# A change to a kernel

A Trainium2 kernel in Tile. Each change is traced through the code before it is run; then its result is given, and at the end why.

## The inputs

From the reference program:

~~~python
D_MODEL = 1024
BATCH = 1
SEQ = 256
DEPTH = 2
N_MIXERS = 2
N_RWKV_LAYERS = (DEPTH + 1) // 2
N_ATTN_LAYERS = DEPTH // 2
RMS_EPS = 1e-6
N_MOD = 6
RWKV_HEAD = 64
RWKV_HEADS = D_MODEL // RWKV_HEAD
D_DECAY_LORA = 64
D_AAA_LORA = 64
D_GATE_LORA = 128
RWKV_GN_EPS = 64e-5
N_DIRS = 2
N_SHIFT_MIX = 6
ATTN_GROUPS = ((128, 1), (512, 4), (2048, 16))
N_GROUPS = len(ATTN_GROUPS)
ATTN_HEADS = 8
ATTN_HEAD_DIM = D_MODEL // ATTN_HEADS
QKV_WIDTH = N_GROUPS * 3 * ATTN_HEADS * ATTN_HEAD_DIM
Q_BLOCK = 64
NEG_INF = -1e30
N_EXPERT_GROUPS = 4
EXPERTS_PER_GROUP = 8
TOP_K_INNER = 2
D_EXPERT = D_MODEL // 4
GRID_W = 64
CTX_LEN = 256
N_MIXERS_2 = 3
N_MOD_2 = 9
NORM_EPS = 1e-6
D_FF = 2816
FFT_GROUPS = 8
FFT_GROUP_W = D_MODEL // FFT_GROUPS
RET_HEADS = D_MODEL // 256
RET_DK = D_MODEL // RET_HEADS
RET_DV = 2 * RET_DK
RET_HK = RET_HEADS * RET_DK
RET_HV = RET_HEADS * RET_DV
RET_CHUNK = 128
ROPE_BASE = 10000.0
ROPE_FREQS = RET_DK // 4
S5_GROUP = 16
S5_STATE = 64
def setup_inputs(seed=0):
    out = dict(first_inputs(seed))
    for name, value in second_inputs(seed + 1).items():
        if name != "x":
            out[name + "_2"] = value
    return out
def setup_inputs(seed=0):
    import zlib
    import numpy as np
    out = dict(_drawn_inputs(seed))
    spreads = {}
    factors = {'norm_tm_g': 4.731,
     'rw_w1': 2.727,
     'rw_w2': 2.856,
     'rw_ln_w': 7.3,
     'rw_ln_b': 31.014,
     'moe_router_g_b': 34.595,
     'moe_router_e_b': 34.355,
     'final_g': 2.745,
     'norm_g_2': 5.314,
     'final_norm_g_2': 8.622,
     'norm_cm_g': 7.6}
    for name, (base, spread) in spreads.items():
        noise = np.random.default_rng([zlib.crc32(name.encode()), seed]).standard_normal(out[name].shape)
        drawn = base * np.exp(spread * noise) if base else spread * noise
        out[name] = jnp.asarray(drawn.astype(out[name].dtype))
    for name, factor in factors.items():
        out[name] = (out[name] * factor).astype(out[name].dtype)
    return out
~~~

## The kernel

This version passes the check below. Parts that the changes do not touch are left out, as marked.

~~~python
import math
from contextlib import ExitStack, contextmanager, nullcontext
import numpy as np
import concourse.bass as bass
from concourse import mybir
F32 = mybir.dt.float32
F32R = mybir.dt.float32r
I32 = mybir.dt.int32
AF = mybir.ActivationFunctionType
OP = mybir.AluOpType
AX = mybir.AxisListType
PSUM = bass.MemoryType.PSUM
P = 128
EPS = 1e-6
def f32(ap):
    return ap.bitcast(F32)
LOADED, STREAMED, NARROW = 16, 48, 8
class Pool:
    def __init__(self, pool, bufs, small):
        self.pool, self.bufs, self.small, self.sizes = pool, bufs, small, {}
    def tile(self, shape, dtype, name, bufs=None):
        n = math.prod(shape[1:])
        m = -(-n // 8) * 8 if self.small else -(-n // 64) * 64
        b = self.bufs if bufs is None else bufs
        if self.small and m >= 512 and name not in self.sizes:
            self.align()
        self.sizes[name] = max(self.sizes.get(name, 0), b * m)
        if n == m:
            return self.pool.tile(shape, dtype, name=name, bufs=b)
        t = self.pool.tile([P, m], dtype, name=name, bufs=b)[:, :n]
        if len(shape) > 2:
            axes = "abcdef"[:len(shape) - 1]
            t = t.rearrange(f"p ({' '.join(axes)}) -> p {' '.join(axes)}", **dict(zip(axes[1:], shape[2:])))
        return t
    def align(self):
        rest = -sum(self.sizes.values()) % 64
        if rest:
            self.tile([P, rest], F32, f"rest{len(self.sizes)}", 1)
@contextmanager
def sbuf(tc, name, bufs, small=False, side=None, **how):
    with tc.tile_pool(name=name, bufs=bufs, **how, **({"side": side} if side else {})) as p:
        q = Pool(p, bufs, small)
        yield q
        if not side:
            q.small = True
            q.align()
class Kern:
    def __init__(self, tc, ins, ctx):
        self.tc, self.nc, self.ins = tc, tc.nc, ins
        nc = self.nc
        ent = ctx.enter_context
        self.const = ent(sbuf(tc, reuse_waits="tile", name="const", small=True, bufs=1))
        self.raw = ent(sbuf(tc, reuse_waits="tile", name="raw", bufs=3))
        self.sm = ent(sbuf(tc, reuse_waits="tile", name="sm", small=True, bufs=2))
        self.nw = ent(sbuf(tc, reuse_waits="tile", name="nw", bufs=2))
        self.mp = ent(tc.tile_pool(reuse_waits="tile", name="mp", bufs=1, space=PSUM))
        self.const.pool.tile([P, 32], F32, name="first")
        self.ident = self.const.tile([P, P], F32, name="ident")
        nc.sync.dma_start(self.ident, ins["ident"])
# ... lines 60 to 65 stand in the diff
        return self.pv[:, o:o + n]
# ... lines 67 to 73 stand in the diff
            with self.tc.issue_after(self.last[1].ins):
                d = self.nc.sync.dma_start(t, src)
        else:
            d = self.nc.sync.dma_start(t, src)
        self.last = (self.nc.cur_bb, d)
        return t
    @contextmanager
    def space(self, kb):
        with sbuf(self.tc, reuse_waits="tile", name="space", bufs=1) as p:
            p.tile([P, kb * 256], F32, name="space")
            yield
    def load_ahead(self, slots):
        for s in slots:
            self.ahead[s] = self.slot(*s)
    @contextmanager
    def splitting(self, bufs=2):
        outer = self.spl
        with sbuf(self.tc, reuse_waits="tile", name="spl", bufs=bufs) as self.spl:
            yield
        self.spl = outer
    def split_slot(self, raw, pieces=4, at=LOADED):
        n = raw.shape[1]
        w = self.spl.tile([P, 2 * n + 64], F32R, name="w")
        wh, wl = w[:, at:at + n], w[:, at + n:at + 2 * n]
        for i in [j + h for h in range(pieces // 2) for j in range(0, pieces, pieces // 2)] or [0]:
            c = slice(i * n // pieces, (i + 1) * n // pieces)
            self.split_to(wh[:, c], wl[:, c], raw[:, c])
        return wh, wl
    def mm3(self, out, lh, ll, rh, rl, start, stop):
        mm = self.nc.tensor.matmul
        mm(out, lh, rh, start=start, stop=False)
        mm(out, lh, rl, start=False, stop=False)
        mm(out, ll, rh, start=False, stop=stop)
    def split_to(self, hi, lo, src):
        self.nc.scalar.copy(hi, src)
        self.nc.vector.tensor_sub(lo, src, f32(hi))
    def rsqrt_small(self, pool, src, scale, bias, n, name):
        nc = self.nc
        x = pool.tile([P, n], F32, name=name + "x")
        y = pool.tile([P, n], F32, name=name + "y")
        a = pool.tile([P, n], F32, name=name + "a")
        nc.vector.tensor_scalar(x, src, scale, bias, op0=OP.mult, op1=OP.add)
        self.newton(y, x, a)
        return y
    def newton(self, y, x, a):
        v = self.nc.vector
        v.tensor_scalar(y.bitcast(I32), x.bitcast(I32), -0.5, 1597463007.0, op0=OP.mult, op1=OP.add)
        for _ in range(3):
            v.tensor_mul(a, y, y)
            v.scalar_tensor_tensor(a, a, -0.5, x, op0=OP.mult, op1=OP.mult)
            i = v.scalar_tensor_tensor(y, a, 1.5, y, op0=OP.add, op1=OP.mult)
        return i
    def square_sums(self, ss, x, T, n=8, g=None, pool=None):
        nc = self.nc
        nt = T // P
        w = 512 // T
        acc = (pool or self.nw).tile([P, w, T], F32, name="acc", bufs=1)
        for k in range(0, n, w):
            sq = self.nw.tile([P, w, T], F32, name="sq") if k else acc
            if g is None:
                nc.scalar.activation(sq, x[:, k:k + w], AF.Square)
            else:
                for i in range(w):
                    nc.scalar.activation(sq[:, i], x[:, k + i], AF.Square, scale=g[:, k + i:k + i + 1])
            if k:
                nc.vector.tensor_add(acc, acc, sq)
        for t in range(nt):
            for i in range(w):
                nc.tensor.matmul(ss[:, :, t], acc[:, i, t * P:(t + 1) * P], self.ones[:, :2],
                                 start=(t == 0 and i == 0), stop=(t == nt - 1 and i == w - 1))
    def spread(self, rb, r, n):
        nc = self.nc
        dg = self.nw.tile([P, n, P], F32, name="sq")
        self.known = nc.vector.tensor_mul(dg, self.ident[:, None].to_broadcast([P, n, P]), r[:, :, None].to_broadcast([P, n, P]))
        nc.tensor.matmul(rb, self.ones, dg.rearrange("p t s -> p (t s)"), start=True, stop=True)
    def rms(self, pp, x, T, n=8, scale=1.0 / 1024, name="mps"):
        ss = pp.tile([P, 2, T // P], F32, name=name)
        self.square_sums(ss, x, T, n)
        return self.rsqrt_small(self.sm, ss[:, 0], scale, EPS, T // P, "rs")
    def rstd(self, pp, x, T, n=8, scale=1.0 / 1024, name="mps"):
# ... lines 154 to 157 left out
    def latenorm(self, pool, x, gs, sh, first=None):
# ... lines 159 to 162 left out
        if first is not None:
# ... lines 164 to 172 left out
    def laterstd(self, pool, x, first=None, rows=True):
        nc, sm = self.nc, self.sm
        n = 1 if first is None else 2
# ... lines 176 to 190 left out
        with self.tc.high_priority(offset=-400):
            for k in range(0 if first is None else 8):
                nc.vector.scalar_tensor_tensor(x[:, k], x[:, k], first[:, k:k + 1], ps[:, 0], op0=OP.mult, op1=OP.mult)
        return rb
    def modnorm(self, wp, x, T, mods, out_h=None, out_l=None, out_f=None, names=("nt", "nu"), pp=None, pname="mps", soon=0):
        nc = self.nc
        with self.tc.high_priority(offset=soon):
            rb = self.rstd(pp or self.mp, x, T, name=pname)
        for k in range(8):
            t = wp.tile([P, T], F32, name=names[0], bufs=2)
            nc.vector.tensor_mul(t, x[:, k], rb)
            u = out_f[:, k] if out_f is not None else wp.tile([P, T], F32, name=names[1], bufs=2)
# ... lines 203 to 208 left out
            if out_h is not None:
                nc.scalar.copy(out_h[:, k], u)
                (nc.gpsimd if k % 3 else nc.vector).tensor_sub(out_l[:, k], u, f32(out_h[:, k]))
    def ffn(self, x, T, mods, gates, s_in, s_out, first=None, pair=None, meanwhile=None):
        tc = self.tc
        with ExitStack() as ctx:
            rb = None
            ap = ctx.enter_context(sbuf(tc, reuse_waits="tile", name="ffa", bufs=1))
            ctx.enter_context(self.space(13 if T == 256 else 15))
            wp = ctx.enter_context(sbuf(tc, reuse_waits="tile", name="ffw", bufs=2))
            pp = ctx.enter_context(tc.tile_pool(reuse_waits="tile", name="ffp", bufs=2, space=PSUM))
# ... lines 220 to 225 left out
            for i, _ in enumerate(self.ffn_steps(x, T, uh, ul, gates, s_in, s_out, wp, pp, rb)):
# ... lines 227 to 229 left out
    def beside(self):
        with self.tc.tile_pool(reuse_waits="tile", name="fip", bufs=1, space=PSUM) as pp:
            self.banks = [(self.mp, "mps"), (pp, "fps")]
            yield
# ... lines 234 to 237 left out
    def narrow(self, raw, ps, nk, rh, rl):
        for n in range(2 * nk):
            if n % 4 == 0:
                wh, wl = self.split_slot(raw[:, n * P:(n + 4) * P], 1, NARROW)
# ... lines 242 to 247 left out
    def ffn_steps(self, x, T, uh, ul, gates, s_in, s_out, wp, pp, rb=None, narrow=False):
        nc = self.nc
        late = rb
        def hidden(j, i, hh, hl):
            nonlocal rb, late
            raw = self.slot(s_in, j * 2 + i)
            if narrow:
                ab = self.bank()
                pa, pb = ab[:, 0], ab[:, 1]
                self.narrow(raw, ab, 8, uh, ul)
            else:
                ab = pp.tile([P, 2, 512], F32, name="ab")
                pa, pb = ab[:, 0, :T], ab[:, 1, :T]
                wh, wl = self.split_slot(raw, at=LOADED if T == 256 else 0)
# ... lines 262 to 268 left out
            if late:
                rb, late = late(), None
            wq, names = (self.nw, ("sq", "sq")) if narrow else (wp, ("sg", "hf"))
            sg = wq.tile([P, T], F32, name=names[0])
            if rb is None:
# ... lines 274 to 285 left out
        def outward(j, hh, hl):
            raw = self.slot(s_out, j)
            if narrow:
                for m in range(0, 8, 2):
                    po = self.bank()
                    self.narrow(raw[:, m * 2 * P:(m * 2 + 4) * P], po, 2, hh, hl)
                    self.gated(x[:, m:m + 2], po, gates[0][:, m:m + 2])
                return
            outs.append((*self.split_slot(raw, at=LOADED if T == 256 else 0), hh, hl))
# ... lines 295 to 299 left out
            if j != 9:
                outs.clear()
# ... lines 302 to 335 left out
    K, M = w.shape
# ... lines 337 to 346 left out
def mods_prepare(K):
    nc = K.nc
    K.pv = K.const.tile([P, K.npv], F32, name="pv")
# ... lines 350 to 352 left out
    K.early = ExitStack()
    K.cst = K.early.enter_context(sbuf(K.tc, name="cs", bufs=1, side="right")).tile([P, 2, 8, 32], F32, name="cst")
# ... lines 355 to 358 left out
    K.mod1 = K.const.tile([P, 96], F32, name="mod1")
    K.mod2 = K.const.tile([P, 2, 144], F32, name="mod2")
def mods_block(K, stream, cb, which):
    for _ in mods_steps(K, stream, cb, which):
        pass
def mods_steps(K, stream, cb, which):
    nc = K.nc
    ps = K.mp.tile([P, 512], F32, name="mps")
    for k in range(8):
        raw = K.slot(stream, cb * 8 + k)
        for j in range(4):
            nc.tensor.matmul(ps[32 * j:32 * j + 32], K.cst[:, which, k], raw[:, j * 512:(j + 1) * 512],
# ... lines 371 to 387 left out
    K.nc.vector.scalar_tensor_tensor(t, sc, 1.0, g, op0=OP.add, op1=OP.mult)
# ... lines 389 to 393 left out
def attention(K, mx, pp, xn, s_qkv, fill):
# ... lines 395 to 397 left out
    with sbuf(tc, reuse_waits="tile", name="at1", bufs=1) as ap, sbuf(tc, name="at2", small=True, bufs=2) as wp:
# ... lines 399 to 402 left out
        for hp in range(4):
            qk = wp.tile([P, 12, 256], F32, name="qk")
            for s in range(6):
                with tc.issue_after(K.known.ins) if hp == 0 and s == 1 else nullcontext():
                    wh, wl = K.split_slot(K.slot(s_qkv, hp * 9 + s))
                pj = [pp.tile([P, 256], F32, name="pj") for _ in range(2)]
# ... lines 409 to 419 left out
            for s in range(3):
                wh, wl = K.split_slot(K.slot(s_qkv, hp * 9 + 6 + s), at=STREAMED)
# ... lines 422 to 430 left out
            for hl in range(2):
# ... lines 432 to 456 left out
                fill(h)
    return oh, ol
def attention_out(K, x, o, gate, s_o):
    with K.splitting(), K.tc.tile_pool(reuse_waits="tile", name="aop", bufs=2, space=PSUM) as pp:
        out_proj(K, pp, x, gate, s_o, *o, 8)
def out_proj(K, pp, x, gate, stream, oh, ol, nk, base=0, name="pj"):
    sl = [None]
    for m in range(8):
        ps = pp.tile([P, x.shape[2]], F32, name=name)
        for k in range(nk):
            u = m * nk + k
            if sl[0] != u // 16:
                sl = [u // 16, *K.split_slot(K.slot(stream, base + u // 16))]
# ... lines 470 to 479 left out
def lay_qkv(w):
    w = np.asarray(w)
    out = []
    for hp in range(4):
        ms = [(g * 3 + j) * 8 + hp * 2 + hl for hl in range(2) for j in range(2) for g in range(3)]
        out.append(units(w, [(k, m) for m in ms for k in range(8)]))
        cs = np.concatenate([np.arange(P) + ((g * 3 + 2) * 8 + hp * 2 + hl) * P for hl in range(2) for g in range(3)])
        out.append(lay_moving(w, cs))
# ... lines 488 to 499 left out
def rwkv(K, mx, norm, fill):
    nc, tc = K.nc, K.tc
    with sbuf(tc, reuse_waits="tile", name="rw1", bufs=1) as ap:
# ... lines 503 to 523 left out
        with K.splitting(), sbuf(tc, reuse_waits="tile", name="rwh", bufs=1) as hp:
# ... lines 525 to 528 left out
            project(K, t, hn, fill)
        with sbuf(tc, reuse_waits="tile", name="rw2", bufs=1) as wp, sbuf(tc, name="rw3", bufs=2) as dp, \
                tc.tile_pool(reuse_waits="tile", name="rwp", bufs=1, space=PSUM) as pp:
            for j0 in range(0, 8, NP):
                for d in range(2):
                    batch(K, t, wp, dp, pp, d, j0, fill)
    return t.v
def rwkv_out(K, x, o, gate):
    nc, tc = K.nc, K.tc
    with K.splitting(), sbuf(tc, reuse_waits="tile", name="rwo", bufs=1) as op, tc.tile_pool(name="rwq", bufs=2, space=PSUM) as pp:
# ... lines 539 to 551 left out
    K.nc.scalar.activation(dst, src, AF.Tanh, scale=0.5)
    K.nc.gpsimd.tensor_scalar(dst, dst, 0.5, 0.5, op0=OP.mult, op1=OP.add)
def project(K, t, hn, fill):
    nc, tc = K.nc, K.tc
    mm = nc.tensor.matmul
    with sbuf(tc, reuse_waits="tile", name="rx1", bufs=1) as ap, sbuf(tc, name="rx2", bufs=2) as wp, \
            tc.tile_pool(reuse_waits="tile", name="rxp", bufs=2, space=PSUM) as pp:
# ... lines 559 to 574 left out
        def lin(w, ms):
            fill(1)
            ps = [pp.tile([P, 256], F32, name="rxps", bufs=4) for _ in ms]
# ... lines 578 to 583 left out
        for s in range(4):
            w = K.split_slot(K.slot("rw_w_k", s))
# ... lines 586 to 589 left out
        wl = K.split_slot(K.slot("rw_l1", 0))
# ... lines 591 to 595 left out
        for s in range(4):
            w = K.split_slot(K.slot("rw_w_r", s))
# ... lines 598 to 600 left out
        for s in range(4):
            wh, wl = K.split_slot(K.slot("rw_w_v", s), at=STREAMED)
# ... lines 603 to 615 left out
        for z, ps in enumerate(lin(K.split_slot(K.slot("rw_l1", 1)), (0, 1))):
# ... lines 617 to 645 left out
def batch(K, t, wp, dp, pp, d, j0, fill):
# ... lines 647 to 723 left out
    for j in range(NP):
        ps = [pp.tile([P, 4, P], F32, name="gr", bufs=2) for _ in range(2)]
# ... lines 726 to 745 left out
    for i in range(12):
        for g in steps:
            next(g, None)
# ... lines 749 to 753 left out
    at = lambda c: slice(c, NB, 4)
# ... lines 755 to 795 left out
    fill(16)
# ... lines 797 to 840 left out
        x = prod(No, ZT)
        yield
        X = tmp("g")
        nc.scalar.copy(X, x)
        dz = prod(X, Z)
        yield
        Z1 = dp.tile(sh, F32, name=f"Z{j}")
        v.tensor_add(Z1, Z, dz)
        Z = Z1
    out[j] = Z
def finish(K, t, wp, dp, pp, d, j0, Y, bs):
    nc = K.nc
    v = nc.vector
    J = slice(j0, j0 + NP)
    sh = [P, NB, 64]
    st = dp.tile([P, 4, NB], F32, name="gst")
    v.tensor_reduce(st[:, 0], Y, AX.X, OP.add)
    v.tensor_scalar(st[:, 0], st[:, 0], 1.0 / 64, None, op0=OP.mult)
    v.tensor_sub(Y, Y, st[:, 0, :, None].to_broadcast(sh))
    sq = wp.tile(sh, F32, name="z")
    nc.scalar.activation(sq, Y, AF.Square)
    v.tensor_reduce(st[:, 1], sq, AX.X, OP.add)
    v.tensor_scalar(st[:, 1], st[:, 1], 1.0 / 64, 64e-5, op0=OP.mult, op1=OP.add)
    K.newton(st[:, 2], st[:, 1], st[:, 3])
    v.tensor_mul(Y, Y, st[:, 2, :, None].to_broadcast(sh))
    ln = dp.tile([P, 2, NP, 64], F32, name="ln", bufs=1)
    nc.sync.dma_start(ln, K.ins["rw_ln"][:, :, J])
    Y4 = Y.rearrange("p (j c) v -> p j c v", j=NP)
    s4 = [P, NP, 4, 64]
    v.tensor_mul(Y4, Y4, ln[:, 0, :, None].to_broadcast(s4))
    v.tensor_add(Y4, Y4, ln[:, 1, :, None].to_broadcast(s4))
    nc.gpsimd.tensor_mul(sq.rearrange("p (j c) v -> p j c v", j=NP), t.v[:, J], bs[:, :, :, None].to_broadcast(s4))
    v.tensor_add(Y, Y, sq)
    g2 = dp.tile([P, 2, NP * 64], F32, name="g2", bufs=1)
    nc.sync.dma_start(g2, K.ins["rw_g2"][d * 8 // NP + j0 // NP])
    gp = pp.tile([P, 4, NP * 64], F32, name="ch", bufs=1)
    for c in range(4):
        for p in range(2):
            nc.tensor.matmul(gp[64 - 64 * p:128 - 64 * p, c], t.hg[:, d, c * 64:c * 64 + 64], g2[:, p],
                             start=True, stop=True)
    gv = gp.rearrange("p c (j v) -> p j c v", j=NP)
    if d == 0:
        t.y0 = dp.tile(sh, F32, name="y0", bufs=1)
        v.tensor_mul(t.y0.rearrange("p (j c) v -> p j c v", j=NP), Y4, gv)
    else:
        v.tensor_mul(Y4, Y4, gv)
        v.tensor_add(t.v[:, J].rearrange("p j c v -> p (j c) v"), t.y0, Y)
def head_cols():
    c = np.arange(1024).reshape(8, 2, 64)
    return np.concatenate([c[:, 0].ravel(), c[:, 1].ravel()])
def lay_rw_l1(w1, a1, g1):
    cat = lambda a: np.concatenate([np.asarray(a)[0], np.asarray(a)[1]], 1)
    return lay_lin(np.concatenate([cat(w1), cat(a1), cat(g1)], 1))
def lay_rw_l2(w):
    return np.asarray(w).reshape(P, 1024)
def lay_rw_g2(g2):
    a = np.asarray(g2).reshape(2, P, 8 // NP, NP, 2, 64).transpose(0, 2, 1, 4, 3, 5)
    return np.ascontiguousarray(a.reshape(16 // NP, P, 2, NP * 64))
def lay_rw_ln(w, b):
    a = np.stack([np.asarray(w), np.asarray(b)]).reshape(2, 8, 2, 64)
    return np.ascontiguousarray(np.repeat(a[:, :, ::-1].transpose(2, 0, 1, 3), 64, axis=0))
def rw_const():
    s = np.arange(P)[:, None]
    t = np.arange(P)[None]
    same = s // 64 == t // 64
    f = -math.exp(-0.5)
    tri = [(s <= t) & same, (s < t) & same, (s > t) & same, (s >= t) & same, (s > t) & same, (s < t) & same]
    a = [f * m for m in tri]
    s, t = np.arange(P)[:, None] % 64, np.arange(64)[None]
    g = [s < t, s <= t, s < t, s > t, s >= t, s > t]
    ones = (np.arange(P)[:, None] // 64 == np.arange(2)[None])
    out = np.zeros((P, 1160), np.float32)
    v = np.concatenate(a + g + [ones], 1)
    out[:, :v.shape[1]] = v
    return out
def rw_masks():
    s, t = np.arange(P)[:, None] % 64, np.arange(64)[None]
    b = lambda n: (s // n == t // n)
    m = [b(8), b(16) & ~b(8), b(32) & ~b(16), ~b(32), s == t]
    return np.ascontiguousarray(np.stack(m, 1)).astype(np.float32)
# ... lines 921 to 941 stand in the diff
        rt = ap.tile([P, 2], F32, name="rt")
        rw = ap.tile([P, 8, 36], F32, name="rw")
        nc.sync.dma_start(rw, K.ins["router"][layer])
        mc = ap.tile([P, 2 * P + 2 * 32 + 36 + 4], F32, name="mc")
        nc.sync.dma_start(mc, K.ins["moe_const"][layer])
        tri, iota, desc = mc[:, :P], mc[:, P:P + 32], mc[:, P + 32:P + 40]
        bias, sel4 = mc[:, P + 40:P + 76], mc[:, P + 76:P + 80]
# ... lines 949 to 955 stand in the diff
        nc.vector.tensor_mul(rs, rw, sh[:, :, None].to_broadcast([P, 8, 36]))
        nc.vector.tensor_mul(rw, rw, gs[:, :, None].to_broadcast([P, 8, 36]))
        ps = K.mp.tile([P, 36], F32, name="mps")
        for k in range(8):
            mm(ps, K.ones, rs[:, k], start=(k == 0), stop=(k == 7))
        nc.vector.tensor_add(bt, ps, bias)
        early = ExitStack()
        with tc.tile_pool(reuse_waits="tile", name="mop", bufs=1, space=PSUM) as pp, sbuf(tc, reuse_waits="tile", name="mo2", small=True, bufs=1) as wp:
            ps = pp.tile([P, 2, 36], F32, name="lp")
            ss = pp.tile([P, 2, 2], F32, name="ss")
            before()
            xs = mx.tile([P, 8, 256], F32, name="m0")
            nc.gpsimd.tensor_copy(xs, x)
            lg = wp.tile([P, 2, 36], F32, name="lg")
            with tc.high_priority(offset=SOON):
                for k in range(8):
                    for t in range(2):
                        mm(ps[:, t], x[:, k, t * P:(t + 1) * P], rw[:, k], start=(k + t == 0), stop=(k == 7 and t == 1))
                K.square_sums(ss, x, 256)
                r = K.rsqrt_small(K.sm, ss[:, 0], 1.0 / 1024, EPS, 2, "rs")
                nc.vector.tensor_copy(rt, r)
            for t in range(2):
                nc.vector.scalar_tensor_tensor(lg[:, t], ps[:, t], r[:, t:t + 1], bt, op0=OP.mult, op1=OP.add)
            gp = early.enter_context(sbuf(tc, reuse_waits="tile", name="mrt", bufs=1, side="right"))
# ... lines 980 to 986 stand in the diff
                loaded[6 + i] = slot(6 + i, b[:, i])
        over = ap.tile([P, 8], F32, name="over")
        more = ap.tile([P, 1], I32, name="more")
        nc.vector.tensor_scalar(over, iota[:, :8], float(CAP), flag, op0=OP.mult, op1=OP.is_lt)
        nc.vector.tensor_reduce(flag, over[:, 1:], AX.X, OP.add)
        nc.vector.tensor_copy(more, flag)
        dt = mx if layer else ap
        moe_round(K, dt, x, mods, gate, slot, pos, gts, iota, sel4, fill, between, (early, gp, tokens))
# ... lines 995 to 1000 stand in the diff
        with tc.If(n > 0):
            with tc.For_i(0, n):
                nc.vector.tensor_scalar(pos, pos, -float(CAP), None, op0=OP.add)
                early = ExitStack()
                gp = early.enter_context(sbuf(tc, reuse_waits="tile", name="mrt", bufs=1, side="right"))
                with tc.tile_pool(reuse_waits="tile", name="mop", bufs=2, space=PSUM) as pp:
                    tokens = rows(K, gp, pp, xs, rt)
                moe_round(K, dt, x, mods, gate, slot, pos, gts, iota, sel4, lambda n: None, lambda b: None, (early, gp, tokens))
def first_max(K, wp, v, desc, name):
    nc = K.nc
    _, a, b, n = sh = list(v.shape)
    m = wp.tile([P, a, b, 1], F32, name=name + "m", bufs=1)
    oh = wp.tile(sh, F32, name=name + "o", bufs=1)
    k = wp.tile([P, a, b, 1], F32, name=name + "k", bufs=1)
    nc.vector.tensor_reduce(m[:, :, :, 0], v, AX.X, OP.max)
    nc.vector.tensor_tensor(oh, v, m.to_broadcast(sh), op=OP.is_ge)
    nc.vector.tensor_mul(oh, oh, desc[:, None, None, 8 - n:].to_broadcast(sh))
    nc.vector.tensor_reduce(k[:, :, :, 0], oh, AX.X, OP.max)
    nc.vector.tensor_tensor(oh, oh, k.to_broadcast(sh), op=OP.is_equal)
    return m, oh
def route(K, wp, lg, desc, pos, gts, pp, tri, flag):
    nc = K.nc
    mm = nc.tensor.matmul
    def tile(shape, name):
        return wp.tile(shape, F32, name=name, bufs=1)
    e = lg[:, :, 4:].rearrange("p t (g e) -> p t g e", g=4)
    v4 = [P, 2, 4, 8]
    m1, o1 = first_max(K, wp, e, desc, "r1")
    gm, goh = first_max(K, wp, lg[:, :, None, :4], desc, "rg")
    e2 = tile(v4, "e2")
    nc.vector.scalar_tensor_tensor(e2, o1, -1e30, e, op0=OP.mult, op1=OP.add)
    m2, o2 = first_max(K, wp, e2, desc, "r2")
    A = tile(v4, "rA")
    gohb = goh[:, :, 0, :, None].to_broadcast(v4)
    nc.vector.tensor_add(A, o1, o2)
    nc.vector.tensor_mul(A, A, gohb)
    ps = pp.tile([P, 3, 32], F32, name="ss")
    a = A.rearrange("p t g e -> p t (g e)")
    mm(ps[:, 0], tri, a[:, 0], start=True, stop=False)
    mm(ps[:, 1], K.ones, a[:, 0], start=False, stop=False)
    mm(ps[:, 1], tri, a[:, 1], start=False, stop=False)
    mm(ps[:, 2], K.ones, a[:, 0], start=False, stop=False)
    mm(ps[:, 2], K.ones, a[:, 1], start=False, stop=True)
    nc.vector.scalar_tensor_tensor(pos, ps[:, :2], 1.0, a, op0=OP.add, op1=OP.mult)
    nc.vector.tensor_scalar(pos, pos, -1.0, None, op0=OP.add)
    nc.vector.tensor_reduce(flag, ps[:, 2], AX.X, OP.max)
    ge = tile([P, 2, 4], "ge")
    nc.vector.tensor_sub(ge, lg[:, :, :4], gm[:, :, 0].to_broadcast([P, 2, 4]))
    nc.scalar.activation(ge, ge, AF.Exp)
    pg = tile([P, 2, 1], "pg")
    nc.vector.tensor_reduce(pg, ge, AX.X, OP.add)
    nc.vector.reciprocal(pg, pg)
    w1 = tile([P, 2, 4, 1], "w1")
    w2 = tile([P, 2, 4, 1], "w2")
    nc.vector.tensor_sub(w2, m2, m1)
    nc.scalar.activation(w2, w2, AF.Exp)
    nc.vector.tensor_scalar(w1, w2, 1.0, None, op0=OP.add)
    nc.vector.reciprocal(w1, w1)
    nc.vector.tensor_mul(w1[:, :, :, 0], w1[:, :, :, 0], pg.to_broadcast([P, 2, 4]))
    nc.vector.tensor_mul(w2, w2, w1)
    nc.vector.tensor_mul(o1, o1, w1.to_broadcast(v4))
    nc.vector.tensor_mul(o2, o2, w2.to_broadcast(v4))
    nc.vector.tensor_add(o1, o1, o2)
    nc.vector.tensor_mul(gts.rearrange("p t (g e) -> p t g e", g=4), gohb, o1)
def rows(K, ap, pp, x, rt):
    nc = K.nc
    th = ap.tile([P, 2, 1024], F32R, name="th")
    tl = ap.tile([P, 2, 1024], F32R, name="tl")
    for t in range(2):
        for q in range(2):
            pt = pp.tile([P, 4, P], F32, name="tp", bufs=2)
            for k in range(4):
                nc.tensor.transpose(pt[:, k], x[:, q * 4 + k, t * P:(t + 1) * P], K.ident)
            c = slice(q * 512, (q + 1) * 512)
            pt = pt.rearrange("p k f -> p (k f)")
            nc.scalar.activation(th[:, t, c], pt, AF.Copy, scale=rt[:, t:t + 1])
            nc.vector.scalar_tensor_tensor(tl[:, t, c], pt, rt[:, t:t + 1], f32(th[:, t, c]), op0=OP.mult, op1=OP.subtract)
    return th, tl
def moe_round(K, dt, x, mods, gate, slot, pos, gts, iota, sel4, fill, between, tokens):
    nc, tc = K.nc, K.tc
    mm = nc.tensor.matmul
    early, gp, tokens = tokens
    with sbuf(tc, reuse_waits="tile", name="mr1", small=True, bufs=1) as ap:
        DT = dt.tile([P, 8 * 256 + 64], F32R, name="m1")[:, STREAMED:STREAMED + 8 * 256].rearrange("p (q t) -> p q t", q=8)
        XT = [ap.tile([P, 8, 16 * CAP], F32, name="XTa")]
        between(ap.tile([P, 2, 2048], F32, name="XTb"))
        XT.append(ap.tile([P, 8, 16 * CAP], F32, name="XTb"))
        gsl = ap.tile([P, 8], F32, name="gsl")
        with tc.tile_pool(reuse_waits="tile", name="moh", bufs=2, space=PSUM) as hp:
            with tc.tile_pool(reuse_waits="tile", name="mog", bufs=2, space=PSUM) as pp, early:
                phs = gather(K, gp, pp, hp, tokens, mods, pos, gts, iota, sel4, slot, DT, XT, gsl, fill)
            with sbuf(tc, reuse_waits="tile", name="mr2", bufs=2) as wp:
                experts(K, wp, hp, x, gate, slot, phs, DT, XT, gsl, fill)
def gate_up(K, hp, slot, XT, q, fill):
    ph = hp.tile([P, 512], F32, name="ph")
    for k in range(8):
        raw = slot(q * 12 + k)
        for j in range(4):
            e = q * 4 + j
            m = K.nc.tensor.matmul(ph[32 * j:32 * j + 32], XT[e // 16][:, k, e % 16 * CAP:(e % 16 + 1) * CAP],
                                   raw[:, j * 512:(j + 1) * 512], start=(k == 0), stop=(k == 7))
        if k % 2:
            fill(FILL[q][k // 2])
    return ph, m
def gather(K, ap, pp, hp, tokens, mods, pos, gts, iota, sel4, slot, DT, XT, gsl, fill):
# ... lines 1106 to 1110 left out
    for n0, n in ((0, 8), (8, 8), (16, 16)):
# ... lines 1112 to 1115 left out
        for k in range(8):
# ... lines 1117 to 1122 left out
            to, g, b = XT[n0 // 16][:, k, n0 % 16 * CAP:(n0 % 16 + n) * CAP], gain[:, k:k + 1], shift[:, k:k + 1]
            if k % 2:
                nc.scalar.activation(to, ps, AF.Identity, scale=g, bias=b)
            else:
                nc.vector.tensor_scalar(to, ps, g, b, op0=OP.mult, op1=OP.add)
        if n0 == 0:
            (ph0, first), (ph1, _) = (gate_up(K, hp, slot, XT, q, fill) for q in range(2))
# ... lines 1130 to 1145 left out
def experts(K, wp, hp, x, gate, slot, phs, DT, XT, gsl, fill):
    nc, tc = K.nc, K.tc
    mm = nc.tensor.matmul
    with tc.tile_pool(reuse_waits="tile", name="moe", bufs=1, space=PSUM) as pp, sbuf(tc, reuse_waits="tile", name="mor", bufs=2) as yp:
        ys = []
        for q in range(8):
            ph = phs[q] if q < 2 else gate_up(K, hp, slot, XT, q, fill)[0]
# ... lines 1153 to 1160 left out
            py = pp.tile([P, 1024], F32, name="py")
            for f in range(2):
                for n in range(2):
                    raw = slot(q * 12 + 8 + f * 2 + n)
                    for j in range(4):
                        mm(py[32 * j:32 * j + 32, n * 512:(n + 1) * 512], hT[:, f, 32 * j:32 * j + 32],
                           raw[:, j * 512:(j + 1) * 512], start=(f == 0), stop=(f == 1))
# ... lines 1168 to 1171 left out
            ys.append((yh, yl))
            fill(FILL[q][4])
# ... lines 1174 to 1202 left out
def fourier(K, x, mods, gate, s_o, dh, dl):
    tc = K.tc
    with K.space(40), sbuf(tc, reuse_waits="tile", name="fou", bufs=1) as up, sbuf(tc, name="fo2", bufs=4) as wp, \
            tc.tile_pool(reuse_waits="tile", name="fop", bufs=7, space=PSUM) as pp:
        uh, ul = K.latenorm(up, x, *mods)
        got = []
        def late():
# ... lines 1210 to 1217 left out
        for g in range(8):
            ah = wp.tile([P, 2, 256], F32R, name="ah")
            al = wp.tile([P, 2, 256], F32R, name="al")
            ch, tk = fourier_group(K, g, uh, ul, ah, al, dh, dl, late)
            ch(pp.tile([P, 2, 256], F32, name="fa"))
            tokens.append(tk)
            if g > 4:
                tokens.pop(0)(pp.tile([P, 2, 256], F32, name="fa"))
# ... lines 1226 to 1229 left out
def dft(K, ap, pool=None):
    raw = K.slot("dft", 0, pool)
    n = raw.shape[1]
    d = ap.tile([P, 2 * n + 64], F32R, name="d")
    d = [d[:, STREAMED + i * n:STREAMED + i * n + n] for i in range(2)]
    for i in range(5):
        c = slice(i * 256, (i + 1) * 256)
        K.split_to(d[0][:, c], d[1][:, c], raw[:, c])
    return d
def fourier_group(K, g, uh, ul, ah, al, dh, dl, late=None):
    def channels(ps):
# ... lines 1241 to 1243 left out
        if late is None:
            K.split_to(ah, al, ps)
            return
        r = late()[0]
# ... lines 1248 to 1250 left out
    def tokens(ps):
# ... lines 1252 to 1256 left out
        if late is not None:
            K.nc.vector.tensor_add(ps[:, 0, :1], ps[:, 0, :1], late()[1][:, g:g + 1])
        K.split_to(uh[:, g, :256], ul[:, g, :256], ps[:, 0])
    return channels, tokens
def fourier_steps(K, x, uh, ul, gate, s_o, ap, dp):
# ... lines 1262 to 1268 left out
    for s in range(4):
        ps = K.bank()
        wh, wl = K.split_slot(K.slot(s_o, s))
# ... lines 1272 to 1291 left out
def retention(K, x, up, xn, gate, s_in, s_out, rc, rope, lg):
# ... lines 1293 to 1295 left out
    with sbuf(tc, reuse_waits="tile", name="re1", bufs=1) as ap, sbuf(tc, name="re2", bufs=2) as wp:
        of = ap.tile([P, 16, 256], F32, name="of")
        with tc.tile_pool(reuse_waits="tile", name="rep", bufs=2, space=PSUM) as pp, tc.tile_pool(name="ren", bufs=1, space=PSUM) as pn:
            for h in range(4):
                W = wp.tile([P, 4, 256], F32, name="W", bufs=1)
                W2 = wp.tile([P, 4, 256], F32, name="rpt", bufs=1)
                with tc.high_priority(offset=-200):
# ... lines 1303 to 1309 left out
                vs = [wp.tile([P, 4, 256], F32, name="rv", bufs=3) for _ in range(2)]
# ... lines 1311 to 1337 left out
                w = [K.split_slot(K.slot(s_in, h * 6 + s), at=STREAMED if s else LOADED) for s in range(3)]
# ... lines 1339 to 1349 left out
                qk(K.split_slot(K.slot(s_in, h * 6 + 3)), q, slice(0, 256))
                sg = wp.tile([P, 4, 256], F32, name="rsg", bufs=1)
                for s in range(2):
                    wh, wl = K.split_slot(K.slot(s_in, h * 6 + 4 + s))
# ... lines 1354 to 1409 left out
def lay_ret_in(w):
    w = np.asarray(w)
    out = []
    for h in range(4):
        def qk(m0):
            return units(w, [(k, m0 + m) for m in range(2) for k in range(8)])
        out.append(qk(8 + h * 2))
        out.append(lay_moving(w, 2048 + h * 512 + np.arange(512)))
        out.append(qk(h * 2))
        out.append(units(w, [(k, 32 + h * 4 + m) for m in range(4) for k in range(8)]))
# ... lines 1420 to 1440 left out
def body(tc, ins, out):
    with ExitStack() as ctx:
        K = Kern(tc, ins, ctx)
        nc = K.nc
        K.pvo, o = {}, 0
# ... lines 1446 to 1448 left out
        K.npv = o
# ... lines 1450 to 1463 left out
        def norm(x, T, mods, **outs):
            with sbuf(tc, reuse_waits="tile", name="nl", bufs=2) as wp:
# ... lines 1466 to 1469 left out
        def gates2(layer, im, f, vs=(0, 1)):
            r = []
            for v in vs:
                t = K.const.tile([P, 8], F32, name=f"ga2{layer}{im}{v}")
                nc.vector.tensor_scalar(t, mod2(v, layer, im), f, None, op0=OP.mult)
                r.append(t)
# ... lines 1476 to 1481 left out
        def fill(n):
            for _ in range(n):
                next(blocks, None)
# ... lines 1485 to 1494 left out
        with ExitStack() as side:
            with sbuf(tc, reuse_waits="tile", name="mx", bufs=1) as mx:
                nc.sync.dma_start(X[:, :, 256:], ins["ctx"])
                o = rwkv(K, mx, lambda h: norm(x, 256, [mods1(0, 0)], out_f=h), fill)
                fill(200)
                K.early.close()
                fia = side.enter_context(sbuf(tc, reuse_waits="tile", name="fia", bufs=1, side="right"))
                steps = side_ffn(0, fia)
                next(steps)
                moe(K, mx, x, lambda: rwkv_out(K, x, o, mod1(0, 2)), mods1(0, 1), mod1(0, 5), 0, "moe0", steps,
                    lambda: u.extend(side_norm(fia, 1, 3)), [("dft", 0), ("qkv", 0), ("qkv", 1)])
            with sbuf(tc, reuse_waits="tile", name="mx", bufs=1) as mx:
                with K.splitting(), K.beside(), sbuf(tc, reuse_waits="tile", name="atu", bufs=1) as up, \
                        tc.tile_pool(reuse_waits="tile", name="atp", bufs=2, space=PSUM) as pp:
# ... lines 1509 to 1511 left out
                    def beside(n):
                        for _ in range(n):
                            next(steps, None)
                    beside(1)
                    norm(x, 256, [mods1(1, 0)], out_h=uh, out_l=ul, pp=pp, pname="po")
                    with tc.high_priority(offset=-300):
                        beside(BESIDE[0])
                    o = attention(K, mx, pp, (uh, ul), "qkv", lambda h: beside(BESIDE[1 + h]))
                    beside(99)
                steps = side_ffn(1, fia)
                next(steps)
# ... lines 1523 to 1534 left out
        with K.splitting(3):
            with sbuf(tc, reuse_waits="tile", name="dft", bufs=1) as dp:
                with tc.high_priority(offset=-2000):
# ... lines 1538 to 1540 left out
            with sbuf(tc, reuse_waits="tile", name="rec", small=True, bufs=1) as rp:
                with tc.high_priority(offset=-1500):
                    rc = decays(K, rp)
                with sbuf(tc, reuse_waits="tile", name="ffu", bufs=1) as up:
# ... lines 1545 to 1547 left out
                with sbuf(tc, reuse_waits="tile", name="mxu", bufs=1) as up:
# ... lines 1549 to 1551 left out
                    for t, m, n in ((slice(256, 512), ms[1], 200), (slice(0, 256), ms[0], 0)):
                        with sbuf(tc, reuse_waits="tile", name="nl", bufs=2) as wp:
# ... lines 1554 to 1561 left out
def lay(a):
# ... lines 1563 to 1572 left out
    pv = [np.concatenate([cols(v.ravel()) for v in vecs[n]], 1) for n, _ in PARAMS if n in vecs]
    pv.append(np.tile(a["ret_decay_logit_2"].reshape(1, 8), (P, 1)))
    w = a["rw_w_rkv"][0]
    d = {
# ... lines 1577 to 1579 left out
        "ctx": tr(a["ctx_2"]),
# ... lines 1581 to 1626 left out
~~~

## The check

Each version is built for the chip and then run in the instruction-level simulator with its race detector on. The run must end, and the outputs must be finite and agree with the reference within bounds. A version can fail by a data race, a semaphore race, a deadlock, NaN or inf, wrong values, a read of memory that it has not written, or a refusal by the build. The simulator fills memory that was never written with NaN and refuses most reads of bytes that still belong to an earlier tile. Tile gives a tile its slot at its first write; tiles of one tag take their slots in the order in which the code first writes them, while other ready work may be reordered; a deadlock over slots is found when the kernel is built. The race detector takes semaphore waits and drains, with what follows from them, as order. Queue order serves between TensorE's matmuls and transposes, except in the row-tile case below; on another engine it does not order a compute instruction's write after an earlier compute instruction's read, whatever the distance. It also counts as data races, when nothing orders them, two engines on one PSUM bank and 32-partition quadrant, reads included; two matmuls from different row tiles of one tiling mode into one bank and quadrant; and two Pool instructions in which different Q7 cores both read or both write the same 16 partitions, the cores being counted from each operand's start partition. A wait on an engine's compute instruction covers its earlier compute instructions. Most reads of SBUF or PSUM bytes last written under another tensor's name are refused, padding included.

## Change 1, to the kernel above

~~~diff
--- before.py
+++ after.py
@@ -60,6 +60,7 @@
         self.ones = self.const.tile([P, P], F32, name="ones")
         nc.vector.memset(self.ones, 1.0)
         self.last = self.spl = None
+        self.ring = []
         self.ahead = {}
     def vec(self, name, n=8):
         o = self.pvo[name]
@@ -67,7 +68,12 @@
     def slot(self, stream, i, pool=None, to=None):
         if (stream, i) in self.ahead:
             return self.ahead.pop((stream, i))
-        t = (pool or self.raw).tile([P, 2048], F32, name="raw") if to is None else to
+        if to is None:
+            if self.ring and not pool:
+                pool = self.ring[0]
+                self.ring.append(self.ring.pop(0))
+            to = (pool or self.raw).tile([P, 2048], F32, name="raw")
+        t = to
         src = self.ins[stream][i]
         t = t[:, :src.shape[1]]
         if self.last and self.last[0] is self.nc.cur_bb:
@@ -921,21 +927,20 @@
 CAP = 32
 SOON = 60
 FRONT = (0, 0, 0, 0, 1, 1)
-FILL = [(0, 0, 0, 0, 1)] + [(1, 1, 1, 1, 1)] * 6 + [(0, 0, 0, 0, 0)]
+FILL = [(0, 1, 0, 1, 1)] + [(1, 1, 1, 1, 0)] * 7
 def moe(K, mx, x, before, mods, gate, layer, s_w, side, after, ahead):
     nc, tc = K.nc, K.tc
     mm = nc.tensor.matmul
     with ExitStack() as ctx:
-        mraw = ctx.enter_context(sbuf(tc, reuse_waits="tile", name="mraw", bufs=6 if side else 9))
-        if side:
-            ctx.enter_context(K.splitting(2))
-            ctx.enter_context(K.beside())
+        mraw = ctx.enter_context(sbuf(tc, reuse_waits="tile", name="mraw", bufs=5))
+        ctx.enter_context(K.splitting(4))
+        ctx.enter_context(K.beside())
+        K.ring = [K.raw, mraw, mraw, K.raw, mraw, mraw, K.raw, mraw]
         ap = ctx.enter_context(sbuf(tc, reuse_waits="tile", name="mo1", small=True, bufs=1))
         loaded = {}
-        def fill(n, late=30):
-            with tc.high_priority(offset=-late):
-                for _ in range(n if side else 0):
-                    next(side, None)
+        def fill(n):
+            for _ in range(n):
+                next(side, None)
         pos = ap.tile([P, 2, 32], F32, name="pos")
         gts = ap.tile([P, 2, 32], F32, name="gts")
         flag = ap.tile([P, 1], F32, name="flag")
@@ -949,7 +954,7 @@
         def slot(i, to=None):
             if i in loaded:
                 return loaded.pop(i)
-            return K.slot(s_w, i, to=to, pool=None if 8 <= i % 12 < 11 and i < 84 and not side else mraw)
+            return K.slot(s_w, i, to=to, pool=None if K.ring else mraw)
         gs, sh = mods
         rs = K.nw.tile([P, 8, 36], F32, name="sq")
         bt = ap.tile([P, 36], F32, name="bt")
@@ -980,7 +985,7 @@
             tokens = rows(K, gp, pp, x, rt)
             route(K, wp, lg, desc, pos, gts, pp, tri, flag)
         def between(b):
-            for i in range(6 if side else 0):
+            for i in range(6):
                 loaded[i] = slot(i)
                 fill(FRONT[i])
             for i in range(2):
@@ -995,6 +1000,7 @@
         fill(99)
         if after:
             after()
+        K.ring.clear()
         K.load_ahead(ahead)
         with tc.issue_after(K.last[1].ins):
             n = nc.values_load(more[0:1, 0:1], min_val=0, max_val=7)
~~~

### Trace

1. The hunks, in order.
- `Kern.__init__` gains `self.ring = []`, a Python list.
- `Kern.slot` takes its pool from the head of `self.ring` and rotates the list, when no `pool` and no `to` is given.
- `FILL` goes from 1 + 6·5 + 0 fills to (0,1,0,1,1) and seven times (1,1,1,1,0).
- `mraw` goes from 6 (with a side) or 9 buffers to 5. `splitting` goes from 2 to 4 and `beside` is unconditional. `K.ring` holds three `K.raw` and five `mraw`.
- `fill` loses its `late` parameter, its priority offset and its test of `side`.
- The local `slot` passes `None` while the ring is non-empty, otherwise `mraw`.
- `between` always preloads six.
- `K.ring.clear()` comes before `load_ahead`.

2. `slot` as Python. With `to` given (`loaded[6 + i] = slot(6 + i, b[:, i])`) the ring is skipped and `t = to`, as before. With a pool given, `not pool` is False: `Pool` defines neither `__len__` nor `__bool__`. With neither given, `pool = self.ring[0]` is taken before `self.ring.append(self.ring.pop(0))`, so the head is used and then moved to the back. The tile is still `[P, 2048]` F32 named "raw" in either pool, and both pools are made with `reuse_waits="tile"`. The reads cover only `t[:, :src.shape[1]]`, the part that the DMA writes.

3. Can a left-out caller still pass `late`? `gather` and `experts` receive `fill` from `moe_round`, which the `For_i` body calls with `lambda n: None`. That lambda takes one argument, so no caller there can pass two. Inside `moe` the calls are `fill(FRONT[i])` and `fill(99)`. Closed.

4. Can `side` be None? `next(None, None)` would raise. Layer 0 passes `steps`. For layer 1 the printed lines are `steps = side_ffn(1, fia)` and `next(steps)` right after the attention block; the call itself is left out. A generator started there, once `beside(99)` has ended the old one, is evidently meant for that `moe`. The 9-buffer arm is then unused. The call is not visible, so a small doubt remains.

5. Period of the ring. The ring has 8 entries: 3 `K.raw` against 3 buffers and 5 `mraw` against 5 buffers. In any window of 8 allocations each pool is asked exactly as often as it has buffers, whatever the starting phase. Allocation n therefore has a free slot once the allocations up to n−8 are released. `before()` also takes ring slots, through `rwkv_out` or `attention_out`, which shifts the phase but not this property. Those tiles are read inside `before()`.

6. How many slots does a side step take? D_FF = 2816 gives 11 blocks of 256. Each block has two `hidden` slots (`self.slot(s_in, j * 2 + i)`) and one `outward` slot, 33 in all. Old fills: FRONT 2 + 1 + 30 = 33. New fills: FRONT 2 + 3 + 7·4 = 33. Both agree with one slot per step. The yields are left out, but the count fits, and `fill(99)` drains any remainder.

7. First trips, for a deadlock. In `between`, `slot(0)` to `slot(4)` take allocations a0 to a4. `fill(1)` takes a5 for the side, `slot(5)` takes a6, and the second `fill(1)` takes a7. Slots 6 and 7 go to XTb's bytes. Eight ring tiles are outstanding, six of them held for `gate_up`. Does anything ask for a8 before `loaded[0]` is read? In `gate_up` with q=0, k=0 to 3 read loaded 0 to 3, and the first fill is `FILL[0][1]` after k=3. That is a8, which needs nothing later than a0, whose readers at k=0 are already traced. The next fill, after k=7, is a9 and needs nothing later than a1, read at k=1. Neither waits on a later reader.
The head of `gather` (lines 1106 to 1110, 1112 to 1122) is left out. An extra fill there could make a8 wait for the k=0 matmuls. Those need XTa and `loaded[0]`, neither of which comes from a side slot. No cycle shows.

8. Middle trip: q=1. Slots 12 and 13 take a10 and a11, then `fill(1)` takes a12. Eight back from a10 is a2, loaded 2, read at k=2 of q=0. Eight back from a14 is a6, loaded 5, read at k=5 of q=0. Side tiles a5 and a7 are read by `narrow` in their own step, through `split_slot`. From there each weight tile is read directly after its load, so allocation n−8 always has its readers earlier in the code. In `experts`, slots 8 to 11 of each q are read at once by the `py` matmuls.

9. DMA order. `issue_after(self.last[1].ins)` chains the loads in code order, so a stalled side load holds back the weight loads behind it. By steps 7 and 8 such a stall ends at a reader traced earlier, which needs only loads ahead of it in the chain. The loads of slots 6 and 7 come after a7, and a7 needs only an allocation from before `between`, released in `before()`. No loop forms.

10. Last trip: q=7. `FILL[7]` is now (1,1,1,1,0), so side steps run inside the last `gate_up`, and `fill(99)` ends them. `after()` may run while the ring is live. It is `side_norm` on `fia`, whose body is left out. The ring is then cleared and `load_ahead` puts three tiles in `K.raw`, whose buffers free once the last weights and side slots are read. Nothing ahead lands in `mraw`, which closes with `moe`. Had the clear been missing, a qkv tile could have been in a closed pool; the line order prevents it.

11. The dynamic loop. `K.ring` is empty, so `pool=None if K.ring else mraw` gives `mraw`, 5 buffers, never the `K.raw` that holds the ahead tiles. `loaded` was emptied by the pops for 0 to 7. Each slot is read before the next loads, so 5 suffice.

12. Space. `mraw` falls by 8192 B from its 6. Inside `moe` the side uses `narrow`: `split_slot(raw[:, n * P:(n + 4) * P], 1, NARROW)` has n = 512, so `w` is 1088 × 4 = 4352 B. Two more buffers add 8704 B. The net is +512 B per partition. The projections in `before()` open their own `splitting()`, so no 16640 B `w` enters this pool by a printed line. Whether 512 B overflows depends on a total that cannot be formed.

13. PSUM. `beside()` gives one `fps` bank, open before whenever `side` was set. `K.bank()` is unchanged and no new PSUM tile exists. With the priority offset gone only scheduling moves, and semaphores follow the traced accesses. Do the new reader mixes matter? `mraw` tiles are now also read by ScalarE and VectorE in `split_to`, and `K.raw` tiles by TensorE. `K.raw` already had both kinds of reader, `mods_steps` matmuls and `split_slot`, under the same `reuse_waits`. The Trainium skill requires DMA completion before a dependent access; those waits are generated per tile.

14. Values. Every index, operand and matmul flag is unchanged; only the buffers differ. The side generator runs all its steps in order.

15. Weighing. The riskiest new access is the third side load, a8, eight allocations after `loaded[0]`. It is closed by `FILL[0][0] = 0` with the k=0 reads ahead of it and by the ring of exactly 3 + 5 buffers. What remains is the 512 B of growth, the left-out layer 1 call and the head of `gather`. No fault has been shown, and the forecast is that the version passes.

Verdict before the run: it passes the check (chance of passing: 84 in 100).

### Result

The version passed the check. It also gave the right result on a Trainium2 chip.

## Why change 1 passed

A near version deadlocked:

~~~text
DeadlockException: Deadlock detected!
Tile gs2101_26241 (needed by I-26242, InstTensorScalarPtr from kernel.py::394) is waiting for a slot of tag 'gs2101' (without tag= or offset=, a tile's tag is its name) of pool 'const' (bufs=1); all of that tag's slots are held by gs2101_24427.
Tile raw_11002 (needed by I-10886, BassTileConditionalBlock from kernel.py::1007) is waiting for a slot of tag 'raw' (without tag= or offset=, a tile's tag is its name) of pool 'raw' (bufs=3); only 1 of that tag's slots is held (by raw_10866), but this control-flow block can't start until as many are free as its body uses.
[cut]
~~~

From that version to this one:

~~~diff
--- before.py
+++ after.py
@@ -937,5 +937,4 @@
         ctx.enter_context(K.beside())
         K.ring = [K.raw, mraw, mraw, K.raw, mraw, mraw, K.raw, mraw]
-        ctx.callback(K.ring.clear)
         ap = ctx.enter_context(sbuf(tc, reuse_waits="tile", name="mo1", small=True, bufs=1))
         loaded = {}
@@ -956,5 +955,5 @@
             if i in loaded:
                 return loaded.pop(i)
-            return K.slot(s_w, i, to=to)
+            return K.slot(s_w, i, to=to, pool=None if K.ring else mraw)
         gs, sh = mods
         rs = K.nw.tile([P, 8, 36], F32, name="sq")
@@ -1002,4 +1001,5 @@
         if after:
             after()
+        K.ring.clear()
         K.load_ahead(ahead)
         with tc.issue_after(K.last[1].ins):
~~~

The place that could most easily have broken is the end of `moe`. `K.load_ahead(ahead)` takes tiles that are read only after the block `with tc.If(n > 0):`, and that block's body loads weights of its own. The printed call lists three tiles.

`K.ring.clear()` before `load_ahead` keeps both sides apart. The ahead tiles go to `K.raw`, and in the body `pool=None if K.ring else mraw` picks `mraw`, which holds no ahead tile.

In the near version the ring stayed live until `ctx` closed, so the body's loads rotated through `K.raw` as well. The message gives the rule: the block "can't start until as many are free as its body uses". It waits for tag 'raw' of pool 'raw' (bufs=3) with one slot held, by `raw_10866`. That is likely an ahead tile, whose reader comes after the block, so neither can proceed. One held slot fits a ring that sends most ahead tiles to `mraw`. The `gs2101` wait is likely a consequence further on.

While the ring is live, up to the end of the first `moe_round`, `fill(99)` and `after()`, three `K.raw` and five `mraw` entries match 3 and 5 buffers, so each load waits at most for those eight or more earlier, whose readers come earlier in the printed code.

The trace in hindsight. Step 11 decided it: the empty ring sends the loop's loads to `mraw`, "never the `K.raw` that holds the ahead tiles". It did not name the rule that a block needs its body's slots free before it starts. Step 10 saw that the clear matters, but guessed "a closed pool"; the near run stopped on tag 'raw' of pool 'raw', bufs=3, with 1 slot held.

Step 15 is false in "closed by `FILL[0][0] = 0`": a fill there would come after k=1, already past the k=0 reads. The ring of 3 + 5 and the code order close it.

Recounted and right: 33 fills before and after, and +512 B.

The result settles the 512 B, the layer 1 call and the left-out head of `gather`, which steps 4, 7 and 12 left open.

To carry over. When a change rotates loads over several pools, check each control-flow block: tiles taken before it and read only after it must leave free as many slots of each tag as the body uses.
